# A change to a kernel

A Trainium2 kernel in Tile for eight cores. Each change is traced through the code before it is run; then its result is given, and at the end why.

## The inputs

From the reference program:

~~~python
D_MODEL = 1024
BATCH = 1
SEQ = 1024
DEPTH = 2
CHUNK = 64
EPS = 1e-6
NEG_INF = -1e30
Q_BLOCK = 128
N_MIXERS = 4
GROUP_W = D_MODEL // N_MIXERS
D_MIX = N_MIXERS * GROUP_W
HEAD_DIM = 64
POOL_WINDOWS = (2, 4, 8, 16)
N_POOL_GROUPS = len(POOL_WINDOWS)
POOL_GROUP = GROUP_W // N_POOL_GROUPS
CA_HEADS = GROUP_W // HEAD_DIM
CA_LEFT_CHUNKS = 8
CA_MAX_REL = 256
CA_REL_SIZE = CHUNK + CA_MAX_REL
SA_HEADS = GROUP_W // HEAD_DIM
IDX_HEADS = 8
IDX_DIM = 64
TOPK_MAX = 256
MLA_HEADS = 4
MLA_NOPE = 64
MLA_ROPE = 32
MLA_V = GROUP_W // MLA_HEADS
Q_LORA = 256
KV_LORA = 128
ROPE_BASE = 10000.0
T5_BUCKETS = 32
T5_MAX_DIST = 128
D_FF = -(-8 * D_MODEL // (3 * 256)) * 256
IN_NAMES = tuple(n for n, _ in IN_SPLITS)
IN_OFFSETS = tuple(int(o) for o in np.cumsum([w for _, w in IN_SPLITS])[:-1])
IN_WIDTH = sum(w for _, w in IN_SPLITS)
kernel_name = 'hybrid_parallel_head_group_streaming_encoder'
_drawn_inputs = setup_float32
def setup_float32(seed: int = 0) -> dict:
    key = jax.random.key(0)
    ks = jax.random.split(key, 24)
    f32 = jnp.float32
    def nrm(k, shape, s):
        return jax.random.normal(k, shape, f32) * s
    def gain(k, shape):
        return 1.0 + 0.05 * jax.random.normal(k, shape, f32)
    L = DEPTH
    return {
        'x': nrm(ks[0], (BATCH, SEQ, D_MODEL), 1.0),
        'c': nrm(ks[1], (BATCH, D_MODEL), 1.0),
        't5_table': nrm(ks[2], (T5_BUCKETS, SA_HEADS), 0.5),
        'w_mod': nrm(ks[3], (L, D_MODEL, 6 * D_MODEL), 0.5 * D_MODEL ** -0.5),
        'b_mod': nrm(ks[4], (L, 6 * D_MODEL), 0.02),
        'g_mix': gain(ks[5], (L, D_MODEL)),
        'w_in': nrm(ks[6], (L, D_MODEL, IN_WIDTH), D_MODEL ** -0.5),
        'pool_w': nrm(ks[7], (L, N_POOL_GROUPS, POOL_GROUP, POOL_GROUP), POOL_GROUP ** -0.5),
        'pool_scale': 1.0 + 0.1 * jax.random.normal(ks[8], (L, GROUP_W), f32),
        'ca_rel': nrm(ks[9], (L, CA_HEADS, CA_REL_SIZE), 0.5),
        'mla_g_cq': gain(ks[10], (L, Q_LORA)),
        'mla_g_ckv': gain(ks[11], (L, KV_LORA)),
        'mla_w_uq': nrm(ks[12], (L, Q_LORA, MLA_HEADS, MLA_NOPE + MLA_ROPE), Q_LORA ** -0.5),
        'mla_w_ukv': nrm(ks[13], (L, KV_LORA, MLA_HEADS, MLA_NOPE + MLA_V), KV_LORA ** -0.5),
        'g_group': gain(ks[14], (L, D_MIX)),
        'w_out': nrm(ks[15], (L, D_MIX, D_MODEL), D_MIX ** -0.5),
        'g_ffn': gain(ks[16], (L, D_MODEL)),
        'ffn_w1': nrm(ks[17], (L, D_MODEL, D_FF), D_MODEL ** -0.5),
        'ffn_w3': nrm(ks[18], (L, D_MODEL, D_FF), D_MODEL ** -0.5),
        'ffn_w2': nrm(ks[19], (L, D_FF, D_MODEL), D_FF ** -0.5),
        'g_final': gain(ks[20], (D_MODEL,)),
    }
def setup_float32(seed=0):
    import zlib
    import numpy as np
    out = dict(_drawn_inputs(seed))
    spreads = {}
    factors = {'pool_scale': 2.856, 'mla_g_cq': 8.0, 'mla_g_ckv': 4.849, 'g_ffn': 2.81}
    for name, (base, spread) in spreads.items():
        noise = np.random.default_rng([zlib.crc32(name.encode()), seed]).standard_normal(out[name].shape)
        drawn = base * np.exp(spread * noise) if base else spread * noise
        out[name] = jnp.asarray(drawn.astype(out[name].dtype))
    for name, factor in factors.items():
        out[name] = (out[name] * factor).astype(out[name].dtype)
    return out
def setup_inputs():
    return {k: jnp.asarray(v).astype(jnp.bfloat16) for k, v in setup_float32(0).items()}
~~~

## The kernel

This version passes the check below. Parts that the changes do not touch are left out, as marked.

~~~python
import math
import numpy as np
import concourse.bass as bass
from concourse import mybir
from concourse.expressions_rust import smax, smin
from concourse.libnrt import PhysicalAddress, get_dma_mask_from_physical, logical_to_physical_core_id
from concourse.kernels.custom_comms.mesh import tile_mesh_allgather_device
BF = mybir.dt.bfloat16
F16 = mybir.dt.float16
F32 = mybir.dt.float32
A = mybir.AluOpType
ACT = mybir.ActivationFunctionType
AX = mybir.AxisListType
NEG = -1.0e30
RG = [list(range(8))]
EPS = 1e-6
TOPK = 256
N_BISECT = 13
L = 2
DFF = 2816
T5_EDGES = (1, 2, 3, 4, 5, 6, 7, 8, 12, 16, 23, 32, 46, 64, 91)
POOL0, CAQ0, CAK0, CAV0, SAQ0 = 0, 256, 512, 768, 1024
SAK0, SAV0, IQ0, IK0, IW0 = 1280, 1344, 1408, 1920, 1984
CQ0, CKV0, KR0 = 1992, 2248, 2376
X_CAK, X_CAV = 0, 256
X_CKV, X_CKVT, X_KRT = 0, 128, 256
X_SAV, X_SAK, X_U = 0, 64, 192
def input_shard_spec():
    return {"x": (None, ("core_a", "core_b", "hbm"), None)}
def _bucket(rel):
    n = np.abs(rel)
    b = np.zeros_like(n)
    for e in T5_EDGES:
        b += n >= e
    return b + np.where(rel > 0, 16, 0)
def _tables():
# ... lines 37 to 52 left out
    cosT = np.tile(np.concatenate([c, c], 0), (4, 1))
    sinT = np.tile(np.concatenate([-s, s], 0), (4, 1))
# ... lines 55 to 64 left out
    powr = np.tile(powr.reshape(1, -1), (128, 1)).astype(np.float32)
    return dict(maskT=maskT, oh=oh, cam=cam, rope=rope, rc=rc, halo=halo, powr=powr,
                ident=np.eye(128, dtype=np.float32))
def _to_bf16(a):
    import ml_dtypes
    return np.ascontiguousarray(a).astype(ml_dtypes.bfloat16)
def kernel(tc, ins, outs):
    nc = tc.nc
    out = outs[0]
    V, S, P, T, D = nc.vector, nc.scalar, nc.gpsimd, nc.tensor, nc.sync
# ... lines 75 to 83 left out
    scr_ca = nc.dram_tensor("scr_ca", [8, 768], BF)
    scr_t5 = nc.dram_tensor("scr_t5", [4, 1152], BF)
# ... lines 86 to 88 left out
    with es:
# ... lines 90 to 96 left out
        NSLOT = 7
        es.enter_context(tc.manual_schedule())
        uo = {}
        def place(top, grp):
            for nm, nb in grp:
                uo[nm] = top
                top += nb
            return top
# ... lines 105 to 112 left out
        def ut(shape, dt, tag, nm, bufs=1):
            return up_.tile(shape, dt, tag=tag, bufs=bufs, offset=uo[tag], name=nm)
        def wslot(shape, nm):
            return wp.tile(shape, BF, tag="w", bufs=NSLOT, name=nm)
        def zt(shape, nm, dt=F32):
            return psZ.tile(shape, dt, tag="z", name=nm)
        def st_(shape, nm):
            return psS.tile(shape, F32, tag="s", name=nm)
        def lnexp():
            S.preload_act_table_set("natural_log_exp_and_others")
# ... lines 123 to 126 left out
        R = tmp1[0:8, 2176:3456]
# ... lines 128 to 130 left out
        c8 = ap.tile([8, 128], BF, name="c8")
        S.dma_start(out=c8[:], in_=ins["c"][0, :].rearrange("(a p) -> a p", p=128))
        tmp3 = wslot([128, 6144], "tmp3")
        wm1 = tmp3[:, 0:2048].rearrange("p (k c) -> p k c", k=8)
        D.dma_start(out=wm1, in_=ins["w_mod"][0, :, bass.ds(pid * 256, 256)].rearrange("(k p) c -> p k c", p=128))
        idb = cp.tile([128, 128], BF, name="idb")
        S.dma_start(out=idb[:], in_=d_id[:, :])
        S.preload_act_table_set("silu_and_others")
        vn1 = tmp2[:, 4096:4224]
        S.dma_start(out=xnat, in_=ins["x"][0, :, :])
        D.dma_start(out=vn1[0:96, :], in_=ins["b_mod"].rearrange("l (a p) -> (l a) p", p=128))
        D.dma_start(out=vn1[96:112, :], in_=ins["g_mix"].rearrange("l (a p) -> (l a) p", p=128))
        D.dma_start(out=vn1[112:128, :], in_=ins["g_ffn"].rearrange("l (a p) -> (l a) p", p=128))
        car = tmp2[0:8, 4352:4672]
        vn2 = tmp2[0:34, 4224:4352]
        def win_tiles(l):
            return {nm: ut([128, 8, n], BF, "w" + nm, f"w{nm}{l}") for nm, n in (("A2", 256), ("A1", 328), ("BK", 256), ("BV", 256), ("Q", 256), ("B2", 416), ("S", 384), ("U", 256))}
        def wsrc(l, c0, c1):
            return ins["w_in"][l, :, c0:c1].rearrange("(k p) c -> p k c", p=128)
        def load_winA1(l, t):
            D.dma_start(out=t["A1"][:], in_=wsrc(l, 1664, 1992))
        def load_win1(l, t):
            D.dma_start(out=t["A2"][:], in_=wsrc(l, 1408, 1664))
            D.dma_start(out=t["BK"][:], in_=wsrc(l, 512, 768))
            D.dma_start(out=t["BV"][:], in_=wsrc(l, 768, 1024))
        def load_winQ(l, t):
            D.dma_start(out=t["Q"][:], in_=wsrc(l, 256, 512))
        def load_win2(l, t):
            D.dma_start(out=t["B2"][:], in_=wsrc(l, 1992, 2408))
        def load_win3(l, t):
            D.dma_start(out=t["S"][:], in_=wsrc(l, 1024, 1408))
            D.dma_start(out=t["U"][:], in_=wsrc(l, 0, 256))
        wins = {0: win_tiles(0)}
        load_winA1(0, wins[0])
        rope = cp.tile([128, 2, 128], F32, name="rope")
        wukv = cp.tile([128, L, 4, 128], BF, name="wukv")
        onesb = cp.tile([128, 128], BF, name="onesb")
        V.memset(onesb[:], 1.0)
        meanb = cp.tile([128, 128], BF, name="meanb")
        V.memset(meanb[:], 1.0 / 1024)
        zb = cp.tile([128, 128], BF, name="zb")
        V.memset(zb[:], 0.0)
        nhalf = cp.tile([128, 1], F32, name="nhalf")
        V.memset(nhalf[:], -0.5)
        epst = cp.tile([128, 1], F32, name="epst")
        V.memset(epst[:], EPS)
        lnsc = cp.tile([128, 1], F32, name="lnsc")
        V.memset(lnsc[:], -0.5 * math.log(96.0))
        pwb = cp.tile([128, L, 2, 128], BF, name="pwb")
        P.memset(pwb[:], 0.0)
        ukT = []
        for l in range(L):
            a = cp.tile([128, 4, 128], BF, name=f"ukT{l}")
            P.memset(a[:], 0.0)
            ukT.append(a)
        qz = cp.tile([128, 4, 128], F16, name="qz")
        P.memset(qz[:], 0.0)
        qrz = cp.tile([128, 4, 128], F16, name="qrz")
        P.memset(qrz[:], 0.0)
        c8s = ap.tile([8, 128], BF, name="c8s")
        S.activation(c8s[:], c8[:], ACT.Silu)
        lnexp()
        S.dma_start(out=car, in_=ins["ca_rel"].rearrange("l h n -> (l h) n"))
        t5 = ap.tile([32, 4], BF, name="t5")
        halo = cp.tile([128, 1], F32, name="halo")
        powr = cp.tile([128, 2 * N_BISECT], F32, name="powr")
        cam = cp.tile([128, 640], BF, name="cam")
        id16 = cp.tile([128, 128], F16, name="id16")
# ... lines 199 to 201 left out
        cT = cp.tile([128, 8], BF, name="cT")
        V.tensor_copy(cT[:], pc[:])
        sq0 = ap.tile([128, 8, 128], BF, tag="sq", name="sq")
        ss0 = ap.tile([128, 2], F32, name="ss0")
# ... lines 206 to 211 left out
        xn0 = ap.tile([128, 8, 128], F16, tag="hx", bufs=2, name="xn0")
        V.tensor_scalar(xn0[:], x8, ss0[:, 0:1], None, op0=A.mult)
        pxn = [psT.tile([128, 4, 128], F16, tag="t", name=f"pxn{q}") for q in range(2)]
        xT = cp.tile([128, 8, 128], F32, name="xT")
# ... lines 216 to 219 left out
        m1s = ap.tile([128, 2], F32, name="m1s")
# ... lines 221 to 223 left out
        m1 = cp.tile([128, 8, 2], F32, name="m1")
        tile_mesh_allgather_device(tc, m1[:], m1s[:], "R p f -> S p R f", replica_groups=RG)
        P.tensor_copy(wins[0]["A2"][0:1, 0, 0:1], m1s[0:1, 0:1])
        D.dma_start(out=wins[0]["A2"][:], in_=wsrc(0, 1408, 1664))
        D.dma_start(out=ohs, in_=d_oh[:, bass.ds(pid * 128, 1152)])
        D.dma_start(out=t5[:], in_=ins["t5_table"][:, :])
        D.dma_start(out=wins[0]["BK"][:], in_=wsrc(0, 512, 768))
        D.dma_start(out=wins[0]["BV"][:], in_=wsrc(0, 768, 1024))
# ... lines 232 to 235 left out
        rcn = cp.tile([128, 2, 128], F32, name="rcn")
        mask = cp.tile([128, 1024], BF, name="mask")
        def late_loads():
            load_winQ(0, wins[0])
            D.dma_start(out=scr_ca[:, :], in_=R[:, bass.ds(smin(pid, 4) * 128, 768)])
            D.dma_start(out=mask[:], in_=d_mask[:, bass.ds((7 - pid) * 128, 1024)])
            D.dma_start(out=powr[:], in_=d_pow[:, :])
            D.dma_start(out=rope[:], in_=d_rope[:, :, bass.ds(pid * 128, 128)])
            D.dma_start(out=cam[:], in_=d_cam[bass.ds(pid, 1), :, :].rearrange("a p c -> (a p) c"))
            D.dma_start(out=wukv[:].rearrange("p l h d -> p l (h d)"), in_=ins["mla_w_ukv"].rearrange("l p h d -> p l (h d)"))
# ... lines 246 to 261 left out
        pv = zt([128, 8, 128], "pv", BF)
        T.transpose(pv[:, 0, :], vn1, idb[:])
        vec = cp.tile([128, 162], F32, name="vec")
        V.tensor_copy(vec[:, 0:128], pv[:, 0, :])
        def vec2():
            pv2 = psT.tile([128, 34], BF, tag="t", name="pv2")
            T.transpose(pv2[:], vn2, idb[0:34, 0:34])
            V.tensor_copy(vec[:, 128:162], pv2[:])
        def v_bmod(l, i):
            return vec[:, 48 * l + 8 * i:48 * l + 8 * i + 8]
        def v_gmix(l):
            return vec[:, 96 + 8 * l:104 + 8 * l]
        def v_gffn(l):
            return vec[:, 112 + 8 * l:120 + 8 * l]
        def v_ggrp(l, t):
            return vec[:, 128 + 8 * l + t:129 + 8 * l + t]
        v_gfin = vec[:, 144:152]
        def v_psc(l, t):
            return vec[:, 152 + 2 * l + t:153 + 2 * l + t]
        def v_gcq(l, t):
            return vec[:, 156 + 2 * l + t:157 + 2 * l + t]
        def v_gckv(l):
            return vec[:, 160 + l:161 + l]
        mask16 = cp.tile([128, 1024], BF, name="mask16")
        modv = cp.tile([128, L, 6, 8], F32, name="modv")
        coefA = cp.tile([128, L, 2, 8], F32, name="coefA")
        def make_coef(l, i):
            g = v_gmix(l) if i == 0 else v_gffn(l)
            V.scalar_tensor_tensor(out=coefA[:, l, i, :], in0=modv[:, l, 3 * i + 1, :], scalar=1.0, in1=g,
                                   op0=A.add, op1=A.mult)
        def rstd_bcast(sqs, n, dim, bias=0.0, nm="", dt=F32):
            ps = zt([128, 128], f"ss{nm}")
            for q, sq in enumerate(sqs):
                T.matmul(ps[:], onesb[:], sq, start=q == 0, stop=q == len(sqs) - 1)
            r = ap.tile([128, 128], F32, name="rstd", bufs=2)
            S.activation(r[:], ps[:], ACT.Ln, bias=epst[:, 0:1], scale=1.0 / dim)
            if dt == F32:
                S.activation(r[:], r[:], ACT.Exp, bias=bias, scale=-0.5)
                return r
            r16 = ap.tile([128, 128], dt, name="rstd16", bufs=2)
            S.activation(r16[:], r[:], ACT.Exp, bias=bias, scale=-0.5)
            return r16
        zwide = zb[:].unsqueeze(1).to_broadcast([128, 4, 128])
        def warm(j, n, w=4):
            for _ in range(n):
                T.matmul(j[:, 0:w, :], zb[:], zwide[:, 0:w, :], start=True, stop=True)
        def residual(ps, l, gi, nwarm):
            sq = ap.tile([128, 8, 128], BF, tag="sq", name="sq")
# ... lines 310 to 320 left out
            r16 = ap.tile([128, 128], F16, name="rstd16", bufs=2)
            r = ap.tile([128, 128], F32, name="rstd", bufs=2)
# ... lines 323 to 325 left out
        def layernorm_T(l, i, r16):
            if r16 is None:
                h = ap.tile([128, 8, 128], F16, tag="hx", bufs=2, name="hT")
                for k in range(4):
                    V.tensor_scalar(h[:, k, :], pxn[0][:, k, :], coefA[:, 0, 0, k:k + 1], modv[:, 0, 0, k:k + 1], op0=A.mult, op1=A.add)
                    S.activation(h[:, 4 + k, :], pxn[1][:, k, :], ACT.Identity, bias=modv[:, 0, 0, 4 + k:5 + k],
                                 scale=coefA[:, 0, 0, 4 + k:5 + k])
                return h
            xa = ap.tile([128, 8, 128], F16, tag="hx", bufs=2, name="xa")
            h = ap.tile([128, 8, 128], F16, tag="hx", bufs=2, name="hT")
# ... lines 336 to 338 left out
            for a, b in ((0, 4), (4, 8)):
                V.tensor_tensor(xa[:, a:b, :], xa[:, a:b, :], r16[:].unsqueeze(1).to_broadcast([128, b - a, 128]), op=A.mult)
                for k in range(a, b):
                    if k % 2:
                        S.activation(h[:, k, :], xa[:, k, :], ACT.Identity, bias=modv[:, l, 3 * i, k:k + 1])
                    else:
                        V.tensor_scalar(h[:, k, :], xa[:, k, :], modv[:, l, 3 * i, k:k + 1], None, op0=A.add)
            return h
        def build_t5():
            for q in range(3):
                p5 = zt([4, 384], f"p5{q}")
                T.matmul(p5[:], t5[:], ohs[:, q * 384:(q + 1) * 384], start=True, stop=True)
                S.activation(r5[:, q * 384:(q + 1) * 384], p5[:], ACT.Copy)
        def load_t5():
            D.dma_start(out=scr_t5[:, :], in_=r5)
            src = scr_t5[:, :]
            for hp in range(2):
                D.dma_start(out=bts[hp], in_=bass.AP(src.tensor, 2304 * hp, [[1, 128], [1152, 2], [1, 1024]]))
        def finish_t5(hp):
            if hp == 0:
                state["b5"] = cp.tile([128, 4, 1024], BF, name="b5")
            P.tensor_copy(state["b5"][:, 2 * hp:2 * hp + 2, :], bts[hp][:, :, ::-1])
        def load_cabias(l):
            if l == 0:
                bc = bc0
            else:
                bc = ap.tile([128, 4, 640], BF, tag="E2a", name="bc")[:]
                src = scr_ca[:, :]
                D.dma_start(out=bc, in_=bass.AP(src.tensor, 4 * 768 * l, [[1, 128], [768, 4], [1, 640]]))
            bcm = ap.tile([128, 4, 640], BF, name="bcm")
            def half(q):
                for h in (2 * q, 2 * q + 1):
                    P.tensor_tensor(bcm[:, h, :], bc[:, h, ::-1], cam[:], op=A.add)
            return bcm, half
        wq = []
        def make_wq():
            for l in range(L):
                a = cp.tile([128, 2, 512], BF, name=f"wq{l}")
                src = wuq[:, l, :, :].rearrange("p k (h d) -> p k h d", h=4)
                P.tensor_copy(a[:, :, 0:256].rearrange("p k (h d) -> p k h d", h=4), src[:, :, :, 0:64])
                P.tensor_copy(a[:, :, 256:384].rearrange("p k (h d) -> p k h d", h=4), src[:, :, :, 64:96])
                rot = a[:, :, 384:512].rearrange("p k (h e d) -> p k h e d", h=4, e=2)
                P.tensor_copy(rot[:, :, :, 0, :], src[:, :, :, 80:96])
                P.tensor_copy(rot[:, :, :, 1, :], src[:, :, :, 64:80])
                wq.append(a)
        def uk_nat(l):
            return tmp2[:, 4672 + 256 * l:4928 + 256 * l].rearrange("p (a b) -> p a b", a=2)
        def copy_uk():
            for l in range(L):
                P.tensor_copy(uk_nat(l).rearrange("p a (h d) -> p (a h) d", h=2), wukv[:, l, :, 0:64])
        def make_ukT(yt, l):
            pk = yt([128, 2, 128], f"pk{l}", BF)
            for hp in range(2):
                k2 = uk_nat(l)
                T.transpose(pk[:, hp, :], k2[:, hp, :], idb[:])
            a = ukT[l]
            for h in range(4):
                r = (h % 2) * 64
                S.activation(a[r:r + 64, h, :], pk[r:r + 64, h // 2, :], ACT.Copy)
        def mmT(ps, hT, cols):
            for k in range(8):
                T.matmul(ps, cols(k), hT[:, k, :], start=k == 0, stop=k == 7)
        state = {}
        def layer(l):
            W = wins[l]
            wA2, wA1, wBK, wBV, wQ, wB2, wS, wU = W["A2"], W["A1"], W["BK"], W["BV"], W["Q"], W["B2"], W["S"], W["U"]
            hT = layernorm_T(l, 0, state['r16'])
            def yt(shape, nm, dt=F32):
                return psT.tile(shape, dt, tag="t", name=nm)
# ... lines 408 to 412 left out
            e1s = ap.tile([128, 128], F16, name="e1s")
            V.tensor_copy(e1s[:], zk[:])
            E1 = ap.tile([128, 8, 128], F16, name="E1")
# ... lines 416 to 423 left out
            iqT = ap.tile([128, 4, 128], F16, name="iqT")
            S.activation(iqT[:], zq[:], ACT.Copy)
            e2a = ap.tile([128, 512], F16, name="e2a")
            e2b = ap.tile([128, 384], F16, name="e2b")
            e2c = ap.tile([128, 224], F16, name="e2c")
            E2a = ap.tile([128, 8, 512], F16, tag="E2a", name="E2a")
            E2b = ap.tile([128, 8, 384], F16, name="E2b")
            E2c = ap.tile([128, 8, 224], F16, name="E2c")
# ... lines 432 to 434 left out
            iw = ap.tile([128, 8], F16, name="iw")
            V.tensor_scalar(iw[:], zw[:], (8.0 ** -0.5) * (64.0 ** -0.5), None, op0=A.mult)
            diag = ap.tile([128, 8, 128], F16, name="diag")
# ... lines 438 to 442 left out
            def ca_keys():
                z4 = zt([128, 2, 128], f"z4{l}")
                for t in range(2):
                    mmT(z4[:, t, :], hT, lambda k: wBK[:, k, 128 * t:128 * t + 128])
                S.activation(e2a[:, X_CAK:X_CAK + 256], z4[:, 0:2, :].rearrange("p a b -> p (a b)"), ACT.Copy)
# ... lines 448 to 473 left out
            def logits(q, hp):
                pl = st_([128, 2, 512], f"lg{l}{q}{hp}")
                for j in range(2):
                    T.matmul(pl[:, j, :], iqT[64 * j:64 * j + 64, hp, :], E1[64 * j:64 * j + 64, 4 * q:4 * q + 4, :],
                             start=True, stop=True)
                rl = ut([128, 2, 512], F16, "rl", "rl", 4)
                if hp % 2 == 0:
                    S.activation(rl[:], pl[:], ACT.Relu)
                else:
                    V.tensor_scalar(rl[:], pl[:], 0.0, None, op0=A.max)
                rls[q, hp] = rl
            def score(q, hp):
                for j in range(2):
                    h = 2 * hp + j
                    T.matmul(sc[q][:], diag[:, h, :], rls[q, hp][:, j, :], start=h == 0, stop=h == 7)
            def caq(t):
                mmT(z7[:, t, :], hT, lambda k: wQ[:, k, 128 * t:128 * t + 128])
            sc16 = ut([128, 1024], F16, "sc16", "sc16")
            mm = ap.tile([128, 2], F32, name="mm")
            def masked(q):
                V.tensor_tensor_reduce(out=sc16[:, 512 * q:512 * q + 512], in0=sc[q][:], in1=mask16[:, 512 * q:512 * q + 512],
                                       scale=1.0, scalar=-3.0e38, op0=A.add, op1=A.max, accum_out=mm[:, q:q + 1])
            units = [(q, hp) for q in range(2) for hp in range(4)]
            ca_keys()
# ... lines 498 to 501 left out
            cqT = ap.tile([128, 2, 128], F16, name="cqT")
# ... lines 503 to 505 left out
            caq(1)
            S.activation(cqT[:], z7[:], ACT.Copy, scale=0.125)
            for i in (2, 4, 6):
                logits(*units[i])
# ... lines 510 to 515 left out
            qa = ap.tile([128, 4, 128], F16, name="qa")
            Q = {}
            def latent():
# ... lines 519 to 527 left out
                junk = ap.tile([128, 128], F32, name="junkc")
                ssk = ap.tile([128, 1], F32, name="ssk")
                S.activation(junk[:], zc[:], ACT.Square, accum_out=ssk[:])
                S.activation(ssk[:], ssk[:], ACT.Ln, bias=epst[:, 0:1], scale=1.0 / 128)
                S.activation(ssk[:], ssk[:], ACT.Exp, scale=-0.5)
                S.activation(e2b[:, X_CKV:X_CKV + 128], zc[:], ACT.Copy, scale=ssk[:, 0:1])
                t1 = ut([128, 2, 128], F32, "ropet", "ropet")
                S.activation(t1[:], z5[:], ACT.Copy)
                P.tensor_tensor(t1[:], t1[:], rope[:], op=A.mult)
                P.tensor_tensor(e2b[:, X_KRT:X_KRT + 128], t1[:, 0, :], t1[:, 1, :], op=A.add)
                zp = yt([128, 8, 128], f"ckvt{l}", F16)
                T.transpose(zp[:, 0, :], e2b[:, X_CKV:X_CKV + 128], id16[:])
# ... lines 540 to 545 left out
                ssq = ap.tile([128, 1], F32, name="ssq")
                jq = ut([128, 256], F16, "cqn", "jq")
                S.activation(jq[:], z8[:], ACT.Square, accum_out=ssq[:])
                S.activation(ssq[:], ssq[:], ACT.Ln, bias=epst[:, 0:1], scale=1.0 / 256)
                S.activation(ssq[:], ssq[:], ACT.Exp, bias=lnsc[:, 0:1], scale=-0.5)
                cqn = ut([128, 256], F16, "cqn", "cqn")
                S.activation(cqn[:], z8[:], ACT.Copy, scale=ssq[:, 0:1])
                Q["cqn"] = cqn
            uE = ap.tile([128, 2, 144], F32, name="uE")
            def sparse():
# ... lines 556 to 558 left out
                for h in range(4):
                    r = (h % 2) * 64
                    S.activation(qz[r:r + 64, h, :], z9[r:r + 64, h // 2, :], ACT.Copy, scale=0.125)
                zs = yt([128, 256], f"zs{l}")
                for k in range(8):
# ... lines 564 to 574 left out
            def queries(i):
                if i == 1:
# ... lines 577 to 583 left out
                    for t in range(2):
                        S.activation(cgT[:, t, :], ct[:, t, :], ACT.Copy, scale=v_gcq(l, t))
                    Q["cgT"] = cgT
                if i == 2:
# ... lines 588 to 595 left out
                    for h in range(4):
                        r = 32 * h
                        P.tensor_tensor(qrz[r:r + 32, h, :], t2[r:r + 32, 0, :], t2[r:r + 32, 1, :], op=A.add)
                    zqa = yt([128, 4, 128], f"zqa{l}")
                    for h in range(4):
                        T.matmul(zqa[:, h, :], ukT[l][:, h, :], qn[:, h // 2, :], start=True, stop=True)
                    S.activation(qa[:], zqa[:], ACT.Copy, scale=v_gckv(l))
            bca = state['bca']
            sel = ut([128, 1024], BF, "sel", "sel")
# ... lines 605 to 608 left out
            def bisect():
                lo = ap.tile([128, 4], F32, name="lo")
# ... lines 611 to 613 left out
                V.tensor_scalar(lo[:, 2:3], lo[:, 1:2], 2.2, 1.0e-30, op0=A.mult, op1=A.max)
                V.scalar_tensor_tensor(out=lo[:, 2:3], in0=lo[:, 0:1], scalar=-2.2, in1=lo[:, 2:3], op0=A.mult, op1=A.max)
                V.reciprocal(lo[:, 3:4], lo[:, 2:3])
                l16 = ap.tile([128, 2], F16, name="l16")
                V.tensor_scalar(l16[:], lo[:, 0:2], lo[:, 3:4], None, op0=A.mult)
                V.tensor_scalar(sc16[:], sc16[:], lo[:, 3:4], -6.0e4, op0=A.mult, op1=A.max)
                V.tensor_tensor(lo[:, 2:3], l16[:, 0:1], l16[:, 1:2], op=A.subtract)
                pb = ap.tile([128, 1], F32, name="pb", bufs=2)
                V.scalar_tensor_tensor(out=pb[:], in0=lo[:, 2:3], scalar=-0.5, in1=l16[:, 0:1], op0=A.mult, op1=A.add)
                steps = ap.tile([128, 2 * N_BISECT], F32, name="steps")
                V.tensor_scalar(steps[:], powr[:], lo[:, 2:3], None, op0=A.mult)
                for it in range(N_BISECT):
                    pp = ap.tile([128, 2], F32, name="pbm", bufs=2)
                    V.tensor_tensor(pp[:], pb[:].to_broadcast([128, 2]), steps[:, 2 * it:2 * it + 2], op=A.add)
                    cnt = ap.tile([128, 1], F32, name="cnt", bufs=2)
                    V.tensor_scalar(sel[:], sc16[:], pb[:, 0:1], 0.5 - TOPK, op0=A.is_ge, op1=A.add, accum_out=cnt[:])
                    yield
                    pn = ap.tile([128, 1], F32, name="pb", bufs=2)
                    V.scalar_tensor_tensor(out=pn[:], in0=cnt[:], scalar=pp[:, 0:1], in1=pp[:, 1:2], op0=A.min, op1=A.max)
                    pb = pn
                V.tensor_scalar(sel[:], sc16[:], pb[:, 0:1], NEG, op0=A.is_lt, op1=A.mult)
            bis = bisect()
            def adv(n):
                for _ in range(n):
                    next(bis, None)
            mixT = ap.tile([128, 8, 128], F16, tag="hx", bufs=2, name="mixT")
            def group_out1(po, sm):
                yss = group_y(po, sm)
                group_ss(yss)
                return yss
            def group_y(po, sm):
                ri = ap.tile([128, 4], F32, name="ri", bufs=2)
                V.reciprocal(ri[:], sm[:])
                y = ut([128, 4, 64], F16, "y", "y", 2)
                V.tensor_tensor(y[:], po[:], ri[:].unsqueeze(2).to_broadcast([128, 4, 64]), op=A.mult)
                return y, ap.tile([128, 1], F32, name="ss", bufs=2)
            def group_ss(yss):
                y, ss = yss
                jj = ut([128, 4, 64], F32, "jj", "jj", 2)
                V.tensor_tensor_reduce(out=jj[:], in0=y[:], in1=y[:], scale=1.0 / 256, scalar=EPS, op0=A.mult, op1=A.add,
                                       accum_out=ss[:])
                P.tensor_tensor(ss[:], ss[:], nhalf[:], op=A.pow)
            def group_diag(yss):
                dr = ap.tile([128, 128], F16, name="dr", bufs=2)
                V.tensor_scalar(dr[:], id16[:], yss[1][:, 0:1], None, op0=A.mult)
                return dr
            def group_out2(yss, dr=None, split=False):
                y, ss = yss
                dr = dr or group_diag(yss)
                pts = []
                for t in range(2):
                    if t == 0 or split:
                        pts.append(yt([128, 2, 128], "ytp"))
                    T.matmul(pts[-1][:, t, :], y[:, 2 * t:2 * t + 2, :], dr[:], start=True, stop=True)
                return pts
            def group_out3(pts, g, eng="D"):
                gam = [vec[:, 128 + 8 * l + 2 * g + t:129 + 8 * l + 2 * g + t] for t in range(2)]
                if eng == "A":
                    for t in range(2):
                        S.activation(mixT[:, 2 * g + t, :], pts[0][:, t, :], ACT.Copy, scale=gam[t])
                    return
                if eng == "AD":
                    S.activation(mixT[:, 2 * g + 1, :], pts[1][:, 1, :], ACT.Copy, scale=gam[1])
                    V.tensor_scalar(mixT[:, 2 * g, :], pts[0][:, 0, :], gam[0], None, op0=A.mult)
                    return
                pt = pts[0]
                V.tensor_tensor(mixT[:, 2 * g:2 * g + 2, :], pt[:, 0:2, :],
                                vec[:, 128 + 8 * l + 2 * g:130 + 8 * l + 2 * g].unsqueeze(2).to_broadcast([128, 2, 128]), op=A.mult)
            dT = ut([128, 2, 128], F16, "dT", "dT")
            def pool0():
                P.tensor_scalar(uE[:, :, 0:16], E2c[:, bass.ds(smax(pid - 1, 0), 1), X_U:X_U + 32].rearrange("p o (a b) -> p (o a) b", a=2),
                                halo[:, 0:1], None, op0=A.mult)
                s2 = ut([128, 2, 143], F32, "s2", "s2")
                P.tensor_tensor(s2[:], uE[:, :, 1:144], uE[:, :, 0:143], op=A.add)
                s4 = ut([128, 2, 141], F32, "s4", "s4")
                P.tensor_tensor(s4[:], s2[:, :, 2:143], s2[:, :, 0:141], op=A.add)
                s8 = ut([128, 137], F32, "s8", "s8")
                P.tensor_tensor(s8[:], s4[:, 1, 4:141], s4[:, 1, 0:137], op=A.add)
                s16 = ut([128, 129], F32, "s16", "s16")
                P.tensor_tensor(s16[:], s8[:, 8:137], s8[:, 0:129], op=A.add)
                pmn = ut([128, 2, 128], F32, "pmean", "pmean")
                P.tensor_tensor(pmn[0:64, 0, :], s2[0:64, 0, 15:143], rcn[0:64, 0, :], op=A.mult)
# ... lines 696 to 700 left out
            def pool1():
                py = yt([128, 2, 128], f"py{l}")
                for t in range(2):
                    T.matmul(py[:, t, :], pwb[:, l, t, :], dT[:, t, :], start=True, stop=True)
                ysc = ut([128, 2, 128], F32, "ysc", "ysc")
                sqp = ut([128, 2, 128], BF, "sqp", "sqp")
                for t in range(2):
                    S.activation(ysc[:, t, :], py[:, t, :], ACT.Copy, scale=v_psc(l, t))
                S.activation(sqp[:], ysc[:], ACT.Square)
                pool["ysc"], pool["sqp"] = ysc, sqp
            def pool2():
                ps = zt([128, 128], f"sspl{l}")
                for t in range(2):
                    T.matmul(ps[:], onesb[:], pool["sqp"][:, t, :], start=t == 0, stop=t == 1)
                y = pool["ysc"]
                P.tensor_tensor(y[:], y[:], vec[:, 128 + 8 * l:130 + 8 * l].unsqueeze(2).to_broadcast([128, 2, 128]), op=A.mult)
                pool["ps"] = ps
            def pool2b():
                r = ap.tile([128, 128], F32, name="rstd", bufs=2)
                S.activation(r[:], pool["ps"][:], ACT.Ln, bias=epst[:, 0:1], scale=1.0 / 256)
                S.activation(r[:], r[:], ACT.Exp, scale=-0.5)
                pool["r"] = r
            def pool3():
                y = pool["ysc"]
                P.tensor_tensor(mixT[:, 0:2, :], y[:], pool["r"][:].unsqueeze(1).to_broadcast([128, 2, 128]), op=A.mult)
            sums = {t: ap.tile([128, 4], F32, name=f"sm{t}") for t in ("ca", "ml", "sa")}
            po = {}
            def get_po(t):
                if t not in po:
                    po[t] = zt([128, 4, 64], f"po{t}{l}")
                return po[t]
            orr = ut([128, 4, 128], F16, "orr", "orr")
            class Head:
                def __init__(self, kind, h, ps=None):
                    self.kind, self.h, self.ps = kind, h, ps
                    self.n = 640 if kind == "ca" else 1024
                def scores(self):
                    h = self.h
                    self.ps = ps = st_([128, 1024], f"{self.kind}{l}{h}")
                    for q in range(2):
                        o = ps[:, 512 * q:512 * q + 512]
                        if self.kind == "ml":
                            T.matmul(o, qa[:, h, :], E2b[:, 4 * q:4 * q + 4, X_CKVT:X_CKVT + 128], start=True, stop=False)
                            T.matmul(o, qrz[:, h, :], E2b[:, 4 * q:4 * q + 4, X_KRT:X_KRT + 128], start=False, stop=True)
                        else:
                            T.matmul(o, qz[:, h, :], E2c[:, 4 * q:4 * q + 4, X_SAK:X_SAK + 128], start=True, stop=h > 0)
                            if h == 0:
                                T.matmul(o, idb[:], state['b5'][:, h, 512 * q:512 * q + 512], start=False, stop=True)
                def bias(self):
                    add = {"ca": lambda: bca[:, self.h, :], "ml": lambda: mask[:], "sa": lambda: sb[self.h]}[self.kind]()
                    self.ns = ut([128, 1024], F32, "ns", "ns", 2)
                    self.mx = ap.tile([128, 1], F32, name="mx", bufs=4)
                    V.tensor_tensor_reduce(out=self.ns[:, 0:self.n], in0=self.ps[:, 0:self.n], in1=add, scale=-1.0,
                                           scalar=3.0e38, op0=A.add, op1=A.min, accum_out=self.mx[:])
                def exp(self):
                    self.pr = ut([128, 1024], F16, "pr", "pr", 2)
                    S.activation(self.pr[:, 0:self.n], self.ns[:, 0:self.n], ACT.Exp, bias=self.mx[:, 0:1], scale=-1.0,
                                 accum_out=sums[self.kind][:, self.h:self.h + 1])
                def transpose(self):
                    self.pt = yt([128, 8, 128], "ptp", F16)
                    for k in range(self.n // 128):
                        T.transpose(self.pt[:, k, :], self.pr[:, k * 128:(k + 1) * 128], id16[:])
                def transpose_copy2(self):
                    self.pts = ut([128, 8, 128], F16, "pts", "pts", 3)
                    for a, b in ((0, 3), (3, 8)):
                        pt = yt([128, 8, 128], "ptp", F16)
                        for k in range(a, b):
                            T.transpose(pt[:, k, :], self.pr[:, k * 128:(k + 1) * 128], id16[:])
                        if a == 0:
                            S.activation(self.pts[:, a:b, :], pt[:, a:b, :], ACT.Copy)
                        else:
                            V.tensor_copy(self.pts[:, a:b, :], pt[:, a:b, :])
                def copy(self, eng):
                    nb = self.n // 128
                    self.pts = ut([128, 8, 128], F16, "pts", "pts", 3)
                    if eng == "A":
                        S.activation(self.pts[:, 0:nb, :], self.pt[:, 0:nb, :], ACT.Copy)
                    else:
                        V.tensor_copy(self.pts[:, 0:nb, :], self.pt[:, 0:nb, :])
                def pv(self):
                    h, k_ = self.h, self.kind
                    if k_ == "ml":
                        self.o = zt([128, 128], f"or{l}{h}")
                        for k in range(8):
                            T.matmul(self.o[:], E2b[:, k, X_CKV:X_CKV + 128], self.pts[:, k, :], start=k == 0, stop=k == 7)
                        return
                    o = get_po(k_)
                    for k in range(self.n // 128):
                        v = caw[:, k, 256 + 64 * h:320 + 64 * h] if k_ == "ca" else E2c[:, k, X_SAV:X_SAV + 64]
                        T.matmul(o[:, h, :], self.pts[:, k, :], v, start=k == 0, stop=k == self.n // 128 - 1)
                def post(self):
                    if self.kind == "ml":
                        V.tensor_scalar(orr[:, self.h, :], self.o[:], v_gckv(l), None, op0=A.mult)
            def ca_scores(p):
                ps = [st_([128, 1024], f"ca{l}{2 * p + j}") for j in range(2)]
                for c0, c1 in ((0, 4), (4, 5)):
                    for j in range(2):
                        T.matmul(ps[j][:, 128 * c0:128 * c1], cqT[64 * j:64 * j + 64, p, :],
                                 caw[64 * j:64 * j + 64, c0:c1, 128 * p:128 * p + 128], start=True, stop=True)
                return [Head("ca", 2 * p + j, ps[j]) for j in range(2)]
            def mk(kind, h):
                hd = Head(kind, h)
                hd.scores()
                heads.append(hd)
            pwt = {}
            w_groups = (range(2), range(2, 5), range(5, 8))
            def pw_at(t):
                q = 0 if t < 2 else 1 if t < 5 else 2
                return pwt[q][:, t - w_groups[q][0], :]
            def w_init(q):
                n = len(w_groups[q])
                pwt[q] = (st_ if q else zt)([128, n, 128], f"pw{l}{q}")
                T.matmul(pwt[q][:], zb[:], zwide[:, 0:n, :], start=True, stop=False, skip_group_check=True)
            def w_out(ks, qs=(0, 1, 2)):
                for k in ks:
                    for q in qs:
                        for t in w_groups[q]:
                            T.matmul(pw_at(t), state['wo'][k // 4][:, k % 4, 128 * t:128 * t + 128], mixT[:, k, :],
                                     start=False, stop=False, skip_group_check=True)
            sbt = ut([128, 3, 1024], BF, "sb", "sb")
            sb = [sel[:]] + [sbt[:, h, :] for h in range(3)]
            def sum_bias():
                for h in range(3):
                    P.tensor_tensor(sbt[:, h, :], sel[:], state['b5'][:, h + 1, :], op=A.add)
            heads = ca_scores(0)
            adv(1)
# ... lines 827 to 834 left out
            for i in range(5):
                if i >= 3:
                    mk("ml", i - 3)
                if i == 4:
                    heads[2].pv()
                if i > 0:
                    heads[i - 1].transpose()
                    heads[i - 1].copy("A")
                heads[i].bias()
                adv(2)
                if i == 2:
# ... lines 846 to 860 left out
                if 0 < i < 3:
                    heads[i - 1].pv()
            for i in (5, 6):
                mk("ml", i - 3)
                if i == 5:
                    heads[3].pv()
                heads[i].bias()
                if i == 5:
                    adv(2)
                else:
                    adv(1)
                    drca = group_diag(yca)
                    adv(1000)
                heads[i - 1].transpose()
                heads[i - 1].copy("A")
                heads[i].exp()
                if i == 5:
                    pool1()
                    yca = group_out1(po["ca"], sums["ca"])
                    if l == 0:
                        state["mod_rest"]()
                else:
                    heads[4].pv()
            sum_bias()
            mk("sa", 0)
            group_out3(group_out2(yca, drca), 1, "A")
            heads[7].bias()
            heads[5].pv()
            heads[7].exp()
            heads[6].transpose()
            heads[4].post()
            mk("sa", 1)
            heads[8].bias()
            heads[8].exp()
            heads[6].copy("D")
            heads[5].post()
            heads[7].transpose()
            heads[7].copy("A")
            pool2()
            mk("sa", 2)
            heads[9].bias()
            heads[9].exp()
            heads[6].pv()
            heads[8].transpose()
            mk("sa", 3)
            heads[10].bias()
            heads[8].copy("D")
            heads[10].exp()
            pool2b()
            heads[6].post()
            w_init(1)
            w_out((2,), (1,))
            heads[9].transpose()
            heads[11].bias()
            heads[11].exp()
            heads[9].copy("D")
            heads[10].transpose()
            heads[7].pv()
            heads[7].post()
            w_out((3,), (1,))
            o = get_po("ml")
            heads[8].pv()
            pool3()
            heads[10].copy("D")
            for h in range(4):
                T.matmul(o[:, h, :], orr[:, h, :], wukv[:, l, h, 64:128], start=True, stop=True)
            heads[9].pv()
            w_init(2)
            yml = group_y(po["ml"], sums["ml"])
            heads[11].transpose_copy2()
            group_ss(yml)
            heads[10].pv()
            w_init(0)
            w_out((2, 3), (0, 2))
            heads[11].pv()
            w_out((0, 1))
            drml = group_diag(yml)
            ysa = group_y(po["sa"], sums["sa"])
            group_ss(ysa)
            group_out3(group_out2(yml, drml), 3, "A")
            w_out((6,))
            psa = group_out2(ysa, split=True)
            w_out((7,))
            group_out3(psa, 2, "AD")
            state["mod_finish"](l)
            if l + 1 < L:
                state["bca"], half = load_cabias(l + 1)
                half(0)
                half(1)
            for t in range(8):
                for k in (4, 5):
                    T.matmul(pw_at(t), state['wo'][k // 4][:, k % 4, 128 * t:128 * t + 128], mixT[:, k, :],
                             start=False, stop=k == 5, skip_group_check=True)
            r16 = residual(pw_at, l, 2, 4)
            if l + 1 < L:
                wins[l + 1] = win_tiles(l + 1)
                load_winA1(l + 1, wins[l + 1])
                load_win1(l + 1, wins[l + 1])
                load_winQ(l + 1, wins[l + 1])
            h2 = layernorm_T(l, 1, r16)
            S.preload_act_table_set("silu_and_others")
            groups = (range(4), range(4, 6), range(6, 8))
            pf = {}
            for ts, mk_ in zip(groups, (st_, st_, yt)):
                t_ = mk_([128, len(ts), 128], f"pf{l}{ts[0]}")
                T.matmul(t_[:], zb[:], zwide[:, 0:len(ts), :], start=True, stop=False, skip_group_check=True)
                for t in ts:
                    pf[t] = t_[:, t - ts[0], :]
            gs = {}
            def up(c):
                w1, w3, w2 = state['ffn'][c]
                pg = zt([128, 4, 128], f"pg{l}{c}")
                for t in range(2):
                    mmT(pg[:, t, :], h2, lambda k: w1[:, k, 128 * t:128 * t + 128])
                for t in range(2):
                    mmT(pg[:, 2 + t, :], h2, lambda k: w3[:, k, 128 * t:128 * t + 128])
                sg = ut([128, 2, 128], F32, "sg", "sg", 3)
                S.activation(sg[:], pg[:, 0:2, :], ACT.Silu)
                g = ut([128, 2, 128], BF, "g", "g", 3)
                V.tensor_tensor(g[:], pg[:, 2:4, :], sg[:], op=A.mult)
                gs[c] = g
            def down(c, ts):
                w1, w3, w2 = state['ffn'][c]
                for q in range(2):
                    for t in ts:
                        T.matmul(pf[t], w2[:, q, 128 * t:128 * t + 128], gs[c][:, q, :],
                                 start=False, stop=c == 10 and q == 1, skip_group_check=True)
# ... lines 988 to 1002 left out
        def load_wo(l, q, after):
            t = wslot([128, 4, 1024], f"wo{l}{q}")
            if after is not None:
                P.tensor_copy(t[0:1, 0, 0:1], after[0:1, 0, 0:1])
            D.dma_start(out=t[:], in_=ins["w_out"][l, 512 * q:512 * q + 512, :].rearrange("(k p) c -> p k c", p=128))
            return t
# ... lines 1009 to 1023 left out
        V.tensor_tensor(modv[:, 0, 0:2, :], m1[:].rearrange("p (i r) j -> p i (r j)", i=2),
                        vec[:, 0:16].rearrange("p (i t) -> p i t", i=2), op=A.add)
        make_coef(0, 0)
        def load_wm(l, c0, n, after=None):
            t = wslot([128, 8, 128 * n], f"wm{l}{c0}")
            if after is not None:
                P.tensor_copy(t[0:1, 0, 0:1], after)
            D.dma_start(out=t[:], in_=ins["w_mod"][l, :, bass.ds(pid * (128 * n) + c0, 128 * n)].rearrange("(k p) c -> p k c", p=128))
            return t
        wm2 = []
        def mod_enter():
            state["m2"] = cp.tile([128, 8, 6], F32, name="m2")
            state["m2cc"] = tc.collective(replica_groups=RG, shared_outs=[state["m2"][:]], sems=1)
            state["m2h"] = state["m2cc"].__enter__()
        def post_z(l, E2c, e2c):
            if l == 0:
                wm2.append((load_wm(0, 2048, 4, e2c[0:1, 0:1]), 4))
                wm2.append((load_wm(1, 0, 2), 2))
                state["wo"] = [load_wo(0, 0, None), load_wo(0, 1, None)]
                state["ffn"] = load_ffn(0, [0])
            else:
                state["m3"], _ = mod_part([(state["wm3"], 4)], "m3")
                state["wo"] = [load_wo(l, 0, E2c), load_wo(l, 1, None)]
                state["ffn"] = load_ffn(l, range(11))
        def mod_part(ws, nm):
# ... lines 1049 to 1056 left out
            ms = ap.tile([128, tot], F32, name="s" + nm)
# ... lines 1058 to 1065 left out
            m = cp.tile([128, 8, tot], F32, name=nm)
            tile_mesh_allgather_device(tc, m[:], ms[:], "R p f -> S p R f", replica_groups=RG)
            return m, ms
        def mod_rest():
            _, ms = mod_part(wm2, "m2")
            state["ffn"] = load_ffn(0, range(1, 11), ms[0:1, 0:1])
        def mod_finish(l):
            def put(l_, i0, n, j, src):
                V.tensor_tensor(modv[:, l_, i0:i0 + n, :].rearrange("p i t -> p (i t)").rearrange("p (r j) -> p r j", j=j), src,
                                vec[:, 48 * l_ + 8 * i0:48 * l_ + 8 * i0 + 8 * n].rearrange("p (r j) -> p r j", j=j), op=A.add)
            if l == 0:
                put(0, 2, 4, 4, state["m2"][:, :, 0:4])
                put(1, 0, 2, 2, state["m2"][:, :, 4:6])
                make_coef(0, 1)
                make_coef(1, 0)
            else:
                put(1, 2, 4, 4, state["m3"][:])
                make_coef(1, 1)
# ... lines 1084 to 1088 left out
        def prepare_finish():
            fin["E3"] = up_.tile([128, 2, 8, 512], BF, tag="E3", offset=0, name="E3")
            V.memset(fin["E3"][:], 0.0)
            fin["dg"] = up_.tile([128, 8, 128], BF, tag="dg", offset=16384, name="dg")
            P.tensor_tensor(fin["dg"][:], idb[:].unsqueeze(1).to_broadcast([128, 8, 128]),
                            v_gfin.unsqueeze(2).to_broadcast([128, 8, 128]), op=A.mult)
        def finish(pf, l):
            E3, dg = fin["E3"], fin["dg"]
            sq = ap.tile([128, 8, 128], BF, tag="sq", name="sq")
            pss = zt([128, 1], "ssf")
            xn = [psT.tile([128, 4, 128], F32, tag="t", name="xn0"), zt([128, 4, 128], "xn1")]
            xb = ap.tile([128, 8, 128], BF, tag="hx", bufs=2, name="xb")
            for t in range(8):
                V.scalar_tensor_tensor(out=xb[:, t, :], in0=pf[t], scalar=modv[:, l, 5, t:t + 1],
                                       in1=xT[:, t, :], op0=A.mult, op1=A.add)
                S.activation(sq[:, t, :], xb[:, t, :], ACT.Square)
                T.matmul(xn[t // 4][:, t % 4, :], xb[:, t, :], dg[:, t, :], start=True, stop=True)
                if t:
                    T.matmul(pss[:], sq[:, t - 1, :], meanb[:, 0:1], start=t == 1, stop=False)
            T.matmul(pss[:], sq[:, 7, :], meanb[:, 0:1], start=False, stop=True)
            r = ap.tile([128, 1], F32, name="rfin")
            S.activation(r[:], pss[:], ACT.Ln, bias=epst[:, 0:1])
            S.activation(r[:], r[:], ACT.Exp, scale=-0.5)
            ys = [up_.tile([128, 512], BF, tag=f"ys{q}", offset=18432 + 1024 * q, name=f"ys{q}") for q in range(2)]
            for q in range(2):
                V.tensor_scalar(ys[q][:, 0:256], xn[0][:, 2 * q:2 * q + 2, :].rearrange("p a b -> p (a b)"), r[:, 0:1], None, op0=A.mult)
                S.activation(ys[q][:, 256:512], xn[1][:, 2 * q:2 * q + 2, :].rearrange("p a b -> p (a b)"), ACT.Copy, scale=r[:, 0:1])
            with tc.collective(replica_groups=RG, shared_outs=[E3[:]], sems=2) as cc:
                for arm in tc.SwitchCoreId([mybir.EngineType.Pool]):
# ... lines 1118 to 1136 left out
~~~

## The check

Each version is built for the chip and then run in the instruction-level simulator with its race detector on. The run must end, and the outputs must be finite and agree with the reference within bounds. A version can fail by a data race, a semaphore race, a deadlock, NaN or inf, wrong values, a read of memory that it has not written, or a refusal by the build. The simulator fills memory that was never written with NaN and refuses most reads of bytes that still belong to an earlier tile. Tile gives a tile its slot at its first write; tiles of one tag take their slots in the order in which the code first writes them, while other ready work may be reordered; a deadlock over slots is found when the kernel is built. The race detector takes semaphore waits and drains, with what follows from them, as order. Queue order serves between TensorE's matmuls and transposes, except in the row-tile case below; on another engine it does not order a compute instruction's write after an earlier compute instruction's read, whatever the distance. It also counts as data races, when nothing orders them, two engines on one PSUM bank and 32-partition quadrant, reads included; two matmuls from different row tiles of one tiling mode into one bank and quadrant; and two Pool instructions in which different Q7 cores both read or both write the same 16 partitions, the cores being counted from each operand's start partition. A wait on an engine's compute instruction covers its earlier compute instructions. Most reads of SBUF or PSUM bytes last written under another tensor's name are refused, padding included.

## Change 1, to the kernel above

~~~diff
--- before.py
+++ after.py
@@ -641,14 +641,22 @@
                 yss = group_y(po, sm)
                 group_ss(yss)
                 return yss
-            def group_y(po, sm):
+            def group_ri(sm):
                 ri = ap.tile([128, 4], F32, name="ri", bufs=2)
                 V.reciprocal(ri[:], sm[:])
+                return ri
+            def group_y(po, sm, ri=None):
+                ri = ri or group_ri(sm)
                 y = ut([128, 4, 64], F16, "y", "y", 2)
                 V.tensor_tensor(y[:], po[:], ri[:].unsqueeze(2).to_broadcast([128, 4, 64]), op=A.mult)
                 return y, ap.tile([128, 1], F32, name="ss", bufs=2)
-            def group_ss(yss):
+            def group_ss(yss, eng="D"):
                 y, ss = yss
+                if eng == "A":
+                    jj = ut([128, 4, 64], F32, "jj", "jj", 2)
+                    S.activation(jj[:], y[:], ACT.Square, scale=1.0 / 16, accum_out=ss[:])
+                    P.tensor_scalar(ss[:], ss[:], EPS, -0.5, op0=A.add, op1=A.pow)
+                    return
                 jj = ut([128, 4, 64], F32, "jj", "jj", 2)
                 V.tensor_tensor_reduce(out=jj[:], in0=y[:], in1=y[:], scale=1.0 / 256, scalar=EPS, op0=A.mult, op1=A.add,
                                        accum_out=ss[:])
@@ -916,28 +924,29 @@
             heads[9].copy("D")
             heads[10].transpose()
             heads[7].pv()
-            heads[7].post()
             w_out((3,), (1,))
             o = get_po("ml")
             heads[8].pv()
             pool3()
             heads[10].copy("D")
+            heads[7].post()
+            riml = group_ri(sums["ml"])
+            risa = group_ri(sums["sa"])
+            heads[9].pv()
+            heads[11].transpose_copy2()
             for h in range(4):
                 T.matmul(o[:, h, :], orr[:, h, :], wukv[:, l, h, 64:128], start=True, stop=True)
-            heads[9].pv()
+            heads[10].pv()
+            yml = group_y(po["ml"], sums["ml"], riml)
+            group_ss(yml, "A")
             w_init(2)
-            yml = group_y(po["ml"], sums["ml"])
-            heads[11].transpose_copy2()
-            group_ss(yml)
-            heads[10].pv()
+            heads[11].pv()
+            ysa = group_y(po["sa"], sums["sa"], risa)
+            group_ss(ysa)
             w_init(0)
             w_out((2, 3), (0, 2))
-            heads[11].pv()
             w_out((0, 1))
-            drml = group_diag(yml)
-            ysa = group_y(po["sa"], sums["sa"])
-            group_ss(ysa)
-            group_out3(group_out2(yml, drml), 3, "A")
+            group_out3(group_out2(yml), 3, "A")
             w_out((6,))
             psa = group_out2(ysa, split=True)
             w_out((7,))
~~~

### Trace

1. Hunks in order.
 - `group_ri(sm)` is split out of `group_y`: tag `ri`, [128,4] F32, bufs=2.
 - `group_y` takes an optional `ri`.
 - `group_ss` gains `eng="A"`: a ScalarE Square of `y` into `jj` with `accum_out=ss`, then a Pool `tensor_scalar` on `ss`.
 - In the layer tail, `heads[7].post()` moves below `heads[10].copy("D")`. `riml` and `risa` are made early.
 - `heads[11].transpose_copy2()` now precedes the `po["ml"]` matmuls. `heads[10].pv()` and `heads[11].pv()` move up, `w_init(2)` and `w_init(0)` move down, and `drml` is built inside `group_out2(yml)`.
 - Tags touched: z, s, t (PSUM), and ri, y, ss, jj, dr, pts.

2. Does every moved read still have its writer first? `heads` 0–3 are ca, 4–7 ml, 8–11 sa. The ml matmuls read `orr[:, h, :]` for h = 0..3, and column 3 comes from `heads[7].post()`. That post stands after `heads[7].pv()` and before the `T.matmul(o[:, h, :], orr[:, h, :], ...)` loop, so all four columns are written. `riml` reads `sums["ml"]`, whose last column is set by `heads[7].exp()`. `risa` reads `sums["sa"]`, whose column 3 is set by `heads[11].exp()`, which the code issues before `heads[9].copy("D")`. Both reads see full tiles.

3. Can the early `risa` stall VectorE in a cycle? VectorE waits for ScalarE's exp of head 11, which needs `heads[11].bias()`, an earlier VectorE instruction, and that needs `mk("sa", 3)` on TensorE. Nothing in that chain needs a later VectorE instruction.

4. Tag `ri`, two slots. Layer 0: ca takes slot 0, riml slot 1, risa slot 0 again. The last reader of ca's `ri` is the `tensor_tensor` in `group_out1` at i == 5, well before. Layer 1: ca slot 1, riml slot 0, risa slot 1; the earlier holders have all been read. Holding riml and risa live together fits exactly.

5. Tag z. First-write order before: or of head 7, po sa (by `heads[8].pv()`), po ml (the loop), pw0. After: the same order. The number of slots is in a left-out line, so take the tight case of two. po sa needs the slot of head 6's `o`, read by `heads[6].post()` earlier. po ml needs the slot of head 7's `o`, read by the moved post. That post sits on VectorE behind `heads[10].copy("D")`, which waits for `heads[10].transpose()`, earlier on TensorE than the ml loop. No loop arises. pw0 now comes after `heads[11].pv()`, and its wait is for `group_y` of ml or sa. Those VectorE reads need ml matmuls or `heads[11].pv()`, both ahead of `w_init(0)` on TensorE. Either freed slot serves.

6. Tag t. `heads[11].transpose_copy2()` takes two tiles. With two slots these replace the tiles of heads 9 and 10. `heads[9].copy("D")` and `heads[10].copy("D")` are both earlier on VectorE. Inside, ScalarE copies blocks 0–2 and VectorE blocks 3–7 from separate tiles. Next come one `ytp` tile for ml and two for sa, each after the head 11 copies. VectorE's queue at the copy holds post 7, riml and risa ahead of it; none waits for a TensorE instruction after the transposes.

7. Tag pts, three slots: heads 8, 9, 10, then 11 takes head 8's. Its reader `heads[8].pv()` precedes. Tag s: pw2 can need the score tile of head 11, read by `heads[11].bias()`, issued earlier; moving `w_init(2)` later only relaxes that.

8. PSUM accumulation. In po sa each head opens with `start=k == 0` on its own 64 columns, which clears the bank's bits. Heads 8, 9, 10, 11 still run whole, one after another, so no open group loses its bits. The ml loop between the pv calls writes another tile, and every ml matmul is a one-shot start/stop. The Trainium skill's PSUM page puts zero regions at bank × quadrant; distinct live tiles do not share a bank, because PSUM tiles are padded to one. The pw groups open with a zero matmul and then add; `w_out((2, 3), (0, 2))` still follows both `w_init(0)` and `w_init(2)`.

9. The new ScalarE Square. Its input is `y`, F16 in SBUF, [128,4,64]; output `jj` F32, same shape; `accum_out` a [128,1] F32 tile. With scale 1/16 each term is y²/256, so `ss` holds the mean of 256 squares, without EPS. The Trainium skill's activation-table page says the accumulator output adds the fp32 results along the free dim. Must `ss` be zeroed first? `ssk` is fresh at `accum_out=ssk[:]` in `latent`, and its result is used as the sum itself. The 3-D free shape is contiguous in both tiles. Square is already run in this layer between Ln and Exp (`S.activation(sqp[:], ysc[:], ACT.Square)`).

10. `P.tensor_scalar(ss[:], ss[:], EPS, -0.5, op0=A.add, op1=A.pow)` gives (mean + EPS)^-0.5, which equals the old path (EPS in the reduce's `scalar`, then pow by `nhalf` = -0.5). Pool touches SBUF only. The op pow on Pool was already in the tensor form, and two-op immediates are the ordinary tensor_scalar shape. The update is elementwise in place. Who orders ScalarE's write, Pool's update and VectorE's `group_diag` read? All go through the one tile `ss`, so Tile puts in the waits.

11. Tags y, ss, jj, dr, two slots each. y: ca, ml, sa; ca's is last read in `group_out2(yca, drca)`, before. ss: first writes stay ca, ml, sa, and ca's is read by `drca`. jj: sa takes ca's slot, and ml's ScalarE write is in the other. Offsets of `jj` come from left-out placement lines, but no tag or size is new; what the bytes may share is not printed. dr: ca, ml, sa in order, with ml's now after sa's reduce on VectorE. That diag waits for Pool, which waits for ScalarE's Square, which waits for ml's `y`, an earlier VectorE write.

12. Python-level: `ri = ri or group_ri(sm)` tests a tile's truth. `dr = dr or group_diag(yss)` already does so with `drca`, a tile of the same pool, and its result is used. `group_out1` calls `group_y(po, sm)` and `group_ss(yss)` with defaults, hence the old path for ca.

13. Weighing: no unwritten read, slot cycle, bank clash or arithmetic change was found. The riskiest new access is the ScalarE accumulation into `ss` followed by Pool's pow. It is closed by scale 1/16 against the old 1/256, EPS moved into `op0=A.add`, and the shared `ss` tile that orders the engines. The residue is the unseen placement of `jj` and Pool's acceptance of the immediate pow. The forecast is a pass.

Verdict before the run: it passes the check (chance of passing: 87 in 100).

### Result

The version was refused by the build.

~~~text
AssertionError: tensor_scalar on nc.gpsimd: op0=add and op1=pow must each be one of bypass, add, subtract, mult, max, min, is_equal, is_gt, is_ge, is_le, is_lt, the Pool engine's TENSOR_SCALAR op set (neuron-cc: NCC_IXCG966 "Instruction engine check failed (Pool)"; a bit-vector op pair is a Vector-engine-only form there, NCC_IBIR766). not_equal and the bit-vector ops run on nc.vector.tensor_scalar; divide, pow, mod and abs_max on neither engine's tensor_scalar
~~~

## Trying a fix

The message names a `tensor_scalar` on `nc.gpsimd` with op0=add and op1=pow. The only printed call of that form is the new line in the `eng == "A"` branch of `group_ss`, `P.tensor_scalar(ss[:], ss[:], EPS, -0.5, op0=A.add, op1=A.pow)`, reached by `group_ss(yml, "A")`. The listed Pool set holds add but not pow, and the message allows pow on neither engine's `tensor_scalar`, so moving the call to VectorE would not help. Step 10 inferred acceptance from the tensor form of pow; step 13 left it open. A repair must supply (mean + EPS)^-0.5 through accepted forms: a single-op add of EPS, then the existing `P.tensor_tensor` pow with `nhalf`, which the default path runs in every layer. The other printed Pool `tensor_scalar`, in `pool0`, uses only mult.

~~~diff
--- before.py
+++ after.py
@@ -656,5 +656,6 @@
                     jj = ut([128, 4, 64], F32, "jj", "jj", 2)
                     S.activation(jj[:], y[:], ACT.Square, scale=1.0 / 16, accum_out=ss[:])
-                    P.tensor_scalar(ss[:], ss[:], EPS, -0.5, op0=A.add, op1=A.pow)
+                    P.tensor_scalar(ss[:], ss[:], EPS, None, op0=A.add)
+                    P.tensor_tensor(ss[:], ss[:], nhalf[:], op=A.pow)
                     return
                 jj = ut([128, 4, 64], F32, "jj", "jj", 2)
~~~

Both replacement forms already build elsewhere: a one-op Pool `tensor_scalar` in `pool0` and the tensor pow in `group_ss`. No tile or slot is added. The two Pool instructions start at the same partition, so each core keeps its own 16 partitions, and Tile orders them through `ss`. The remaining risk is what the refusal hid: the moved `jj` and `y` writes under left-out placement, and the slot counts of tags z and t. That risk looks modest. Chance of passing: 88 in 100.

The patched version passed the check.

The run confirms that the build accepts the split form and that the reordered tail passes with it; no run tested the moved lines alone, and the patched version was not run on a chip. The patch cures the fault: the refused op pair is gone and the value is the same. It gives up only the merging of add and power into one Pool instruction. The printed code shows no other place to mend.

## Why change 1 failed

The deciding rule is the message's own: each op of a `tensor_scalar` on Pool must belong to that instruction's set. Before the change these lines kept to it because the power ran as a `tensor_tensor` with its exponent in `nhalf`, a form which that set does not govern, and EPS entered through the `scalar` of the VectorE reduce. The `eng == "A"` branch lost that place for EPS and merged both ops into one `tensor_scalar`. Of the two, add is in the set and pow is not.

On a chip. The build refuses this version, so no program exists and nothing reaches a chip.

The trace in hindsight. Step 10 went wrong. It says "The op pow on Pool was already in the tensor form, and two-op immediates are the ordinary tensor_scalar shape", and so carries legality from one instruction to another that has its own op set. Step 13 named "Pool's acceptance of the immediate pow" as a residue and still forecast a pass.

The printed code gave a warning, though not the set itself. The old `group_ss` spends a constant tile, set by `V.memset(nhalf[:], -0.5)`, on what one immediate would do, and no printed `tensor_scalar` of the kernel before the change uses pow, on Pool or on VectorE.

The arithmetic in steps 9 and 10 holds: 1/16 squared is 1/256, and EPS is added once. The patched version keeps the reordering of steps 2 to 8, still sends ml's Square to ScalarE, and passed.

To carry over. When a change folds a constant-tile operand into an immediate, check the op against the op set of the new instruction on that engine; that pow is accepted by Pool's `tensor_tensor` says nothing about `tensor_scalar`.
